# A change to a kernel

A Trainium2 kernel in Tile. Each change is traced through the code before it is run; then its result is given, and at the end why.

## The inputs

From the reference program:

~~~python
D_MODEL = 1024
BATCH = 1
SEQ = 1024
DEPTH = 1
PLE_DIM = 256
NSA_HEADS = 8
NSA_KV_GROUPS = 2
NSA_REP = NSA_HEADS // NSA_KV_GROUPS
NSA_HEAD_DIM = 64
NSA_WIDTH = NSA_HEADS * NSA_HEAD_DIM
CMP_BLOCK = 32
CMP_STRIDE = 16
SEL_BLOCK = 64
N_SEL = 16
WINDOW = 512
SEL_Q_CHUNK = 16
MLA_HEADS = 8
Q_LORA = 256
KV_LORA = 128
QK_NOPE = 64
QK_ROPE = 32
V_DIM = 64
MLA_WIDTH = MLA_HEADS * V_DIM
ROPE_THETA = 10000.0
MAX_POS_OFFSET = 4096
D_FF = 2816
CONV_WIDTH = 3
Q_BLOCK = 128
EPS = 1e-6
NEG = -1e30
BIG = 1e9
IN_SIZES = (NSA_WIDTH, 6 * NSA_KV_GROUPS * NSA_HEAD_DIM, 3 * NSA_HEADS, Q_LORA, KV_LORA, QK_ROPE, 2 * D_MODEL)
N_IN = NSA_WIDTH + 6 * NSA_KV_GROUPS * NSA_HEAD_DIM + 3 * NSA_HEADS + Q_LORA + KV_LORA + QK_ROPE + 2 * D_MODEL
kernel_name = 'hybrid_nsa_mla_gated_convffn_ple'
~~~

The reference program's inputs, by name, type and shape:

~~~text
x: float32 [1, 1024, 1024]
p: float32 [1, 1, 1024, 256]
positions: int32 [1, 1024]
g_pre_mix: float32 [1, 1024]
w_in: float32 [1, 1024, 3768]
nsa_pos_k: float32 [1, 32, 64]
nsa_pos_v: float32 [1, 32, 64]
nsa_ck_w1: float32 [1, 2048, 64]
nsa_ck_b1: float32 [1, 64]
nsa_ck_w2: float32 [1, 64, 64]
nsa_cv_w1: float32 [1, 2048, 64]
nsa_cv_b1: float32 [1, 64]
nsa_cv_w2: float32 [1, 64, 64]
mla_g_q: float32 [1, 256]
mla_w_uq: float32 [1, 256, 768]
mla_g_kv: float32 [1, 128]
mla_w_ukv: float32 [1, 128, 1024]
w_br_nsa: float32 [1, 512, 1024]
w_br_mla: float32 [1, 512, 1024]
w_o: float32 [1, 1024, 1024]
g_post_mix: float32 [1, 1024]
g_pre_ffn: float32 [1, 1024]
w_up: float32 [1, 1024, 5632]
w_conv: float32 [1, 3, 5632]
b_conv: float32 [1, 5632]
w_down: float32 [1, 2816, 1024]
g_post_ffn: float32 [1, 1024]
w_ple: float32 [1, 256, 1024]
w_ple_gate: float32 [1, 1024, 1024]
g_ple: float32 [1, 1024]
~~~

## The kernel

This version passes the check below. Parts that the changes do not touch are left out, as marked.

~~~python
import math
from contextlib import ExitStack
import concourse.bass as bass
import concourse.tile as tile
from concourse import mybir
from concourse._compat import with_exitstack
F32 = mybir.dt.float32
F32R = mybir.dt.float32r
BF = mybir.dt.bfloat16
AF = mybir.ActivationFunctionType
OP = mybir.AluOpType
AX = mybir.AxisListType
PSUM = bass.MemoryType.PSUM
DRAM = bass.MemoryType.DRAM
T = 1024
D = 1024
NT = T // 128
NK = D // 128
EPS = 1e-6
NEG = -1e30
FF = 2816
NF = FF // 128
N_IN = 3768
INV_FREQ = [1.0, 0.5623413324356079, 0.3162277638912201, 0.17782793939113617,
            0.10000000149011612, 0.05623413249850273, 0.03162277489900589,
            0.017782794311642647, 0.009999999776482582, 0.005623413249850273,
            0.003162277629598975, 0.0017782794311642647, 0.0010000000474974513,
            0.000562341301701963, 0.0003162277571391314, 0.00017782794020604342]
def dap(t, off, dims):
    return bass.AP(tensor=t.tensor, offset=t.offset + off, ap=[list(d) for d in dims])
def f32(a):
    return a.bitcast(F32)
class Item:
# ... lines 34 to 40 stand in the diff
        self.items, self.n_load, self.n_split, self.pos = [], 0, 0, 0
        self.parts = None
        self.part_bufs = 2
    def add(self, item):
        self.items.append(item)
        return item
    def _load(self):
# ... lines 48 to 54 stand in the diff
        shape = [int(n) for n in it.src.shape[1:]]
        if len(shape) == 2:
            dst = dst.rearrange("p (a b) -> p a b", b=shape[1])
        if len(shape) == 3:
            dst = dst.rearrange("p (a b c) -> p a b c", b=shape[1], c=shape[2])
            for j in range(shape[1]):
                self.nc.sync.dma_start(dst[:, :, j], it.src[:, :, j])
# ... lines 62 to 68 stand in the diff
        it = self.items[self.n_split]
        raw = it.raw[:it.parts, :it.cols]
        if it.custom:
            if it.alloc is None:
                return False
            it.alloc(raw)
        elif it.alloc is None and self.parts is None:
            return False
        else:
            if it.alloc is not None:
                hi, lo = it.alloc()
            else:
                hi = self.parts([128, 1024], F32R, "whi", bufs=self.part_bufs)
                lo = self.parts([128, 1024], F32R, "wlo", bufs=self.part_bufs)
                hi, lo = hi[:it.parts, :it.cols], lo[:it.parts, :it.cols]
            nc.scalar.activation(hi, raw, AF.Copy)
            nc.vector.tensor_sub(lo, raw, f32(hi))
            it.hl = (hi, lo)
        self.n_split += 1
        return True
    def splits(self, upto):
        while self.n_split < min(upto, len(self.items)):
            self.loads()
# ... lines 92 to 99 stand in the diff
        self.loads()
    def get(self, ahead=1):
        i = self.pos
        self.splits(i + 1)
        self.pos += 1
        self.splits(i + 1 + ahead)
        return self.items[i].hl
def attend(units, fills):
    t, start = 0.0, []
    for u in units:
        start.append(t)
        t += len(u.T)
    start.append(t)
    ev, last = [], -20.0
    for k, u in enumerate(units):
        lo = start[k - u.back + 1] if k >= u.back else -20.0
        lo = max(lo, last, start[k] - 24.0)
        if u.after is not None:
            lo = max(lo, start[k - 1] + u.after)
        last = max(start[k] - 8.0, lo + 1.0)
        if u.hook is not None:
            ev.append((start[k] + u.at, -1, u.hook))
        for j, f in enumerate(u.S):
            ev.append((lo + (last - lo) * (j + 0.5) / len(u.S), 0, f))
        for j, fs in enumerate(u.T):
            for d, f in enumerate(fs):
                ev.append((start[k] + j + d * 1.0, 1 + len(fs) - d, f))
    for a, da, b, db, fs in fills:
        t0, t1 = start[a] + da, start[b] + db
        for j, f in enumerate(fs):
            ev.append((t0 + (t1 - t0) * (j + 0.5) / len(fs), 9, f))
    for _, _, f in sorted(ev, key=lambda e: e[:2]):
        f()
@with_exitstack
def tile_hybrid_layer(ctx: ExitStack, tc: tile.TileContext, x, p, positions, g_pre_mix, w_in,
                      nsa_pos_k, nsa_pos_v, nsa_ck_w1, nsa_ck_b1, nsa_ck_w2, nsa_cv_w1, nsa_cv_b1,
                      nsa_cv_w2, mla_g_q, mla_w_uq, mla_g_kv, mla_w_ukv, w_br_nsa, w_br_mla, w_o,
                      g_post_mix, g_pre_ffn, w_up, w_conv, b_conv, w_down, g_post_ffn, w_ple,
                      w_ple_gate, g_ple, out):
    nc = tc.nc
    class Pool:
        def __init__(self, name, **kw):
            self.es = ExitStack()
            if kw.get("space") is not DRAM:
                kw.setdefault("reuse_waits", "tile")
            self.pool = self.es.enter_context(tc.tile_pool(name=name, bufs=1, **kw))
        def __call__(self, shape, dt, name, bufs=1):
# ... lines 147 to 152 left out
    W = Weights(nc, wpool, 3)
    def mm3(ps, lh, ll, rh, rl, start, stop, more=False):
        nc.tensor.matmul(ps, lh, rh, start=start, stop=False, skip_group_check=more)
        nc.tensor.matmul(ps, lh, rl, start=False, stop=False, skip_group_check=more)
        nc.tensor.matmul(ps, ll, rh, start=False, stop=stop, skip_group_check=more)
    def split_evac(hi, lo, ps):
        nc.scalar.activation(hi, ps, AF.Copy)
        nc.vector.tensor_sub(lo, ps, f32(hi))
    def split_pool(hi, lo, src, g=1):
        nc.scalar.activation(hi, src, AF.Copy)
        (nc.gpsimd if g else nc.vector).tensor_tensor(lo, src, f32(hi), op=OP.subtract)
    def bcast_row(t, n):
        return dap(t, 0, [[0, 128], [1, n]])
    ident = consts([128, 128], F32, "ident")
    nc.gpsimd.memset(ident, 1.0)
    nc.gpsimd.affine_select(ident, ident, pattern=[[1, 128]], compare_op=OP.is_equal, fill=0.0,
                            base=0, channel_multiplier=-1)
    identb = consts([128, 128], BF, "identb")
    nc.gpsimd.tensor_copy(identb, ident)
    mdiag = consts([128, 128], BF, "mdiag")
    nc.gpsimd.memset(mdiag, 0.0)
    nc.gpsimd.affine_select(mdiag, mdiag, pattern=[[-1, 128]], compare_op=OP.is_ge, fill=NEG,
                            base=0, channel_multiplier=1)
    mfar = consts([128, 128], BF, "mfar")
    nc.gpsimd.memset(mfar, 0.0)
    nc.gpsimd.affine_select(mfar, mfar, pattern=[[1, 128]], compare_op=OP.is_ge, fill=NEG,
                            base=-1, channel_multiplier=-1)
    mcmp = consts([128, NT, 64], BF, "mcmp")
    nc.gpsimd.memset(mcmp, 0.0)
    nc.gpsimd.affine_select(mcmp, mcmp, pattern=[[128, NT], [-16, 64]], compare_op=OP.is_ge,
                            fill=NEG, base=-31, channel_multiplier=1)
    stat = consts([128, 64], F32, "stat")
    gates = consts([128, NT, 24], F32, "gates")
    wcT = consts([128, 4, 2 * NF], F32, "wcT")
    mhalf = consts([128, 2], F32, "mhalf")
    nc.gpsimd.memset(mhalf, -0.5)
    def rsqrt(st):
        nc.gpsimd.tensor_scalar(st, st, EPS, None, op0=OP.add)
        nc.gpsimd.tensor_tensor(st, st, mhalf[:, :int(st.shape[1])], op=OP.pow)
    def in_cols(c0, n=128):
        return dap(w_in, c0, [[N_IN, 128], [128 * N_IN, NK], [1, n]])
    items1 = [W.add(Item(dap(w_in, 1280 + 2 * c * 128 * N_IN, [[N_IN, 128], [128 * N_IN, 2], [1, 440]]),
                         880, custom=True)) for c in range(4)]
    W.add(Item(in_cols(1720), 1024))
    uq_items = [W.add(Item(dap(mla_w_uq, k * 128 * 768, [[768, 128], [1, 768]]), 768, custom=True))
                for k in range(2)]
    ukv_item = W.add(Item(dap(mla_w_ukv, 0, [[1024, 128], [1, 1024]]), 1024, custom=True))
    NM = 3
    for c0 in [1720 + 128 * m for m in range(1, NM)] + [512, 640, 768, 1024]:
        W.add(Item(in_cols(c0), 1024))
    for c in range(2):
        W.add(Item(dap(w_in, 896 + 4 * c * 128 * N_IN,
                       [[N_IN, 128], [128 * N_IN, 4], [256, 2], [1, 128]]), 1024))
    for c0 in [0, 128, 256, 384] + [1720 + 128 * m for m in range(NM, 16)]:
        W.add(Item(in_cols(c0), 1024))
# ... lines 208 to 216 stand in the diff
        chunks.append(range(n, n + size))
        n += size
    assert n == NF
    down_items = [[[W.add(Item(dap(w_down, f * 128 * D, [[D, 128], [1, D]]), D, custom=True)),
                    W.add(Item(g_d[f][:, :], T, custom=True))] for f in fs] for fs in chunks]
    wpg_items = [W.add(Item(dap(w_ple_gate, k * 128 * D, [[D, 128], [1, D]]), D, custom=True)) for k in range(NK)]
    ple_items = [W.add(Item(dap(w_ple, k * 128 * D, [[D, 128], [1, D]]), D, custom=True)) for k in range(2)]
    def into(hi, lo):
        return lambda raw: split_evac(hi, lo, raw)
    def take(items):
        W.splits(W.pos + len(items))
        W.pos += len(items)
    gm_d = dram([16, 128, T], F32, "gm_d")
    x2_d = dram([NT, 128, D], F32, "x2_d")
    q_d = dram([8, 2, 96, T], F32, "q_d")
    k_d = dram([4, 2, 128, T], F32, "k_d")
    kr_d = dram([2, 32, T], F32, "kr_d")
    v_d = dram([8, NT, 128, 128], F32, "v_d")
    ps1 = Pool("ps1", space=PSUM)
    def bank():
        return ps1([128, 512], F32, "pT", bufs=3)
    def two_banks():
        return ps1([128, 2, 512], F32, "sc", bufs=2)
    hp = Pool("hp", side="right")
    hh, hl = [None, None], [None, None]
    for c in (1, 0):
        hh[c], hl[c] = hp([128, NK, 512], F32R, f"hh{c}"), hp([128, NK, 512], F32R, f"hl{c}")
    def tok(a, k, t):
        return a[t // 4][:, k, (t % 4) * 128:(t % 4 + 1) * 128]
    W.parts = Pool("wparts", side="right")
    gmp = Pool("gmp", side="right")
    a0 = Pool("a0", side="right")
    cth, ctl = a0([128, 3, T], F32R, "cth"), a0([128, 3, T], F32R, "ctl")
    a1 = Pool("a1", side="right")
    gpm = a1([128, D], F32, "gpm")
    w1h, w1l = a1([128, NK, 440], F32R, "w1h"), a1([128, NK, 440], F32R, "w1l")
    xts = {}
    def load_x(t):
        xts[t] = a1([128, D], F32, "xt", bufs=5)
        nc.sync.dma_start(xts[t], x[0, t * 128:(t + 1) * 128, :])
    posi = a1([8, 128], mybir.dt.int32, "posi")
    gqk = a1([128, 384], F32, "gqk")
    load_x(0)
    nc.sync.dma_start(posi, dap(positions, 0, [[128, 8], [1, 128]]))
    nc.sync.dma_start(gpm, bcast_row(g_pre_mix, D))
    W.loads()
    W.fetch(items1[3], a1, "xt", 5)
# ... lines 264 to 268 left out
    for c, it in enumerate(items1):
        it.alloc = (lambda c: lambda raw: split_evac(
            w1h[:, 2 * c:2 * c + 2], w1l[:, 2 * c:2 * c + 2],
            raw.rearrange("p (a b) -> p a b", b=440)))(c)
    def prep(t):
# ... lines 274 to 277 left out
        ps = two_banks().rearrange("p a (b m) -> p (a b) m", m=128)
        ts = slice((t % 4) * 128, (t % 4 + 1) * 128)
        n = NK if t else 4
        for b in range(0, NK, n):
            cs = slice(b * 128, (b + n) * 128)
# ... lines 283 to 286 left out
            split_evac(hh[t // 4][:, b:b + n, ts], hl[t // 4][:, b:b + n, ts], ps[:, b:b + n])
# ... lines 288 to 292 left out
        ps = bank()
# ... lines 294 to 305 left out
    for i, f in enumerate(INV_FREQ):
# ... lines 307 to 311 left out
    nc.vector.tensor_scalar(kk, ang, 1.0 / (2.0 * math.pi), 12582912.0, op0=OP.mult, op1=OP.add)
    nc.vector.tensor_scalar(kk, kk, 12582912.0, None, op0=OP.subtract)
# ... lines 314 to 316 left out
    for c in (c1, c2, c3):
        nc.vector.scalar_tensor_tensor(ang, kk, -c, ang, op0=OP.mult, op1=OP.add)
# ... lines 319 to 322 left out
    nc.vector.tensor_scalar(kk, kk, -1.0, 0.5 * math.pi, op0=OP.mult, op1=OP.add)
# ... lines 324 to 328 left out
    def tok1(t):
        ps = bank()
        for k in range(NK):
            mm3(ps[:, :440], tok(hh, k, t), tok(hl, k, t), w1h[:, k], w1l[:, k], k == 0, k == NK - 1)
# ... lines 333 to 352 left out
    def tok1_tr(t):
        ts = slice(t * 128, (t + 1) * 128)
        ps = bank().rearrange("p (a b) -> p a b", b=128)
# ... lines 356 to 362 left out
    def fproj2(evacs):
        wts = [[a.rearrange("p (k m) -> p k m", m=128) for a in W.get(ahead=int(j == 0))]
               for j in range(len(evacs))]
        for c in range(2):
            cs = slice(c * 512, (c + 1) * 512)
            for (wh, wl), evac in zip(wts, evacs):
                ps = bank()
                for k in range(NK):
                    mm3(ps, wh[:, k], wl[:, k], hh[c][:, k], hl[c][:, k], k == 0, k == NK - 1)
# ... lines 372 to 374 left out
    def merge_evac(m):
        hold = {}
        def run(c, cs, ps):
            if c == 0:
                hold["t"] = gmp([128, T], F32, "gms", bufs=2)
# ... lines 380 to 396 left out
    def ukv_split(raw):
        r = raw.rearrange("p (h s d) -> p s h d", s=2, d=64)
        split_evac(wkh, wkl, r[:, 0])
        split_evac(wvh, wvl, r[:, 1])
    for k, it in enumerate(uq_items):
        it.alloc = into(wuh[:, k], wul[:, k])
    ukv_item.alloc = ukv_split
    take(uq_items + [ukv_item])
    def mla_q(t):
        ts = slice(t * 128, (t + 1) * 128)
        qm = a2([128, 8, 96], F32, "qm", bufs=2)
        for hf in range(2):
            ps = bank()
            hs = slice(hf * 384, (hf + 1) * 384)
# ... lines 411 to 425 left out
    def mla_qt(t, qm):
        ts = slice(t * 128, (t + 1) * 128)
        ps = two_banks().rearrange("p a (b m) -> p (a b) m", m=128)
# ... lines 429 to 433 left out
    def mla_v(t):
        ts = slice(t * 128, (t + 1) * 128)
        ps = bank()
# ... lines 437 to 441 left out
    def mla_k(pr, c):
        cs = slice(c * 512, (c + 1) * 512)
        ps = bank()
        wh, wl = (w[:, 2 * pr:2 * pr + 2].rearrange("p h d -> p (h d)") for w in (wkh, wkl))
# ... lines 446 to 448 left out
        nc.sync.dma_start(k_d[pr].rearrange("n p t -> p n t")[:, :, cs], f32(kx))
# ... lines 450 to 462 left out
    KA = [[kv([128, T], F32R, f"KA{b}{g}") for g in range(2)] for b in range(2)]
    KB = [[kv([128, T], F32R, f"KB{b}{g}") for g in range(2)] for b in range(2)]
# ... lines 465 to 472 left out
    kcT = [cp([128, T], F32, f"kcT{n}") for n in range(2)]
    for n in range(2):
        fproj(lambda c, cs, ps, n=n: nc.scalar.activation(kcT[n][:, cs], ps, AF.Copy))
    kbs, w1s, b1s = [], [], []
    def cmp_build(n):
# ... lines 478 to 483 left out
        nc.scalar.dma_start(w1t, dap(w1, 0, [[64, 128], [128 * 64, 16], [1, 64]]))
# ... lines 485 to 487 left out
        nc.scalar.dma_start(b1t, dap(b1, 0, [[1, 64], [1, 1]]))
        ps = bank()
# ... lines 490 to 493 left out
        for g in range(2):
            for par in range(2):
                src = kcT[n][g * 64:(g + 1) * 64, :]
                src = bass.AP(tensor=src.tensor, offset=src.offset + par,
                              ap=[list(src.ap[0]), [2, 16], [16, 63]])
                pp = posT[g * 64:(g + 1) * 64, par:32:2]
                nc.vector.tensor_tensor(kb[par * 64:(par + 1) * 64, :, g * 63:(g + 1) * 63], src,
                                        pp[:, :, None].to_broadcast([64, 16, 63]), op=OP.add)
        kbs.append(kb), w1s.append(w1t), b1s.append(b1t)
    def cmp_mm(n):
        ps = bank()
# ... lines 505 to 508 left out
        ps = bank()
# ... lines 510 to 518 left out
    def k_evac(b):
        def run(c, cs, ps):
            for g in range(2):
                gs = slice(g * 64, (g + 1) * 64)
# ... lines 523 to 526 left out
    jrow = cp([1, T], F32, "jrow")
    nc.gpsimd.iota(jrow, pattern=[[1, T]], base=0, channel_multiplier=0, allow_small_or_imprecise_dtypes=True)
    for b in range(2):
# ... lines 530 to 537 left out
        nc.gpsimd.tensor_scalar(KBc[b][0:1, :], jrow[:, 0:64], 16.0, 31.0, op0=OP.mult, op1=OP.add)
# ... lines 539 to 551 left out
    w2 = [[a.rearrange("p (k m) -> p k m", m=256) for a in W.get(ahead=1 - j)] for j in range(2)]
    for t in range(NT):
        ps = bank()
        for k in range(NK):
            mm3(ps[:, :256], tok(hh, k, t), tok(hl, k, t), w2[k // 4][0][:, k % 4], w2[k // 4][1][:, k % 4],
                k == 0, k == NK - 1)
# ... lines 558 to 561 left out
    def q_evac(f):
        def run(c, cs, ps):
            for s in range(2):
                h = 2 * f + s
                hs = slice(s * 64, (s + 1) * 64)
                nc.scalar.activation(QA[c][0:64, h], ps[hs], AF.Copy, scale=0.125)
                nc.vector.scalar_tensor_tensor(QA[c][64:128, h], ps[hs], 0.125, f32(QA[c][0:64, h]),
                                               op0=OP.mult, op1=OP.subtract)
# ... lines 570 to 593 left out
    def q_form(i, g):
        qb = QB[i % 2][g]
        if i < 6:
            nc.gpsimd.tensor_tensor(qb[32:33], f32(qb[32:33]), inc[32:33, g, :, None].to_broadcast([1, 4, 128]),
                                    op=OP.add)
        nc.gpsimd.tensor_scalar(qb[64:128], f32(q_part(0, 64, i, slice(4 * g, 4 * g + 4))),
# ... lines 600 to 603 left out
        hook, at, after = None, 0.0, None
    def segments(n):
        return [(0, 256)] if n == 128 else [(0, n)] if n <= 512 else [(0, n // 2), (n // 2, n // 2)]
    def row_max(u, r, ps, n):
        segs = segments(n)
        src = ps[:, :len(segs), :min(segs[0][1], n)]
        nc.vector.tensor_reduce(u.nm[:, r:r + 1], src, axis=AX.XY, op=OP.max, negate=True)
        return src
    def row_exp(u, r, dst, src):
        nc.scalar.activation(dst.rearrange("p (a b) -> p a b", b=int(src.shape[2])), src,
# ... lines 614 to 618 left out
    def front(u, key, cols, a, m=128):
# ... lines 620 to 622 left out
        tq = PL["tq"]
# ... lines 624 to 627 left out
    def back(u, key, oT, v, a, first, last):
        ph, pl = u.hold.pop(key)
        nc.tensor.matmul(oT[:, a:], v, ph, start=first, stop=False)
# ... lines 631 to 634 left out
    def nsa_unit(i, g, b):
# ... lines 636 to 642 left out
        def c_step():
# ... lines 644 to 652 left out
            nc.vector.tensor_tensor(pc, ps, mx[:, :, None].to_broadcast([128, 4, 64]),
                                    op=OP.subtract)
            nc.scalar.activation(pc, pc, AF.Exp)
            nc.vector.tensor_reduce(sums, pc, axis=AX.X, op=OP.add)
# ... lines 657 to 661 left out
        def s_step(r):
            def run():
                if r == 0:
                    P_tag[0] ^= b == 1
                    P = hp([128, 4, T], F32, "hl0" if b == 2 else ("hl1", "hh1")[P_tag[0]])
# ... lines 667 to 669 left out
                for si, (o, w) in enumerate(segs):
# ... lines 671 to 676 left out
                for si, (o, w) in enumerate(segs):
                    nc.tensor.matmul(ps[:, si, :w], q_part(0, 128, i, 4 * g + r), KA[b - 1][g][:, k0 + o:k0 + o + w],
                                     start=False, stop=True)
                src = row_max(u, r, ps, n)
                pv = u.P[r][:, :n]
                row_exp(u, r, pv, src)
# ... lines 683 to 686 left out
        def s_group(r0, n_r):
            rs = range(r0, r0 + n_r)
            def run():
# ... lines 690 to 692 left out
                for r in rs:
# ... lines 694 to 697 left out
                    else:
                        u.P[r] = PL["pS"]([128, 512], F32, "pS", bufs=6)
# ... lines 700 to 702 left out
                for j in range(n_r // 2):
                    pair = (j, j + n_r // 2)
                    for r in pair:
                        nc.tensor.matmul(ps[:, r, :w], qb[:, r0 + r], KB[b - 1][g][:, :w], start=True, stop=False)
                    for r in pair:
                        nc.tensor.matmul(ps[:, r, n - 128:n], identb, mdiag, start=False, stop=False)
                    for r in pair:
# ... lines 710 to 722 left out
        if b == 0:
            u.S = [c_step]
        elif i >= 4:
            u.S = [s_step(r) for r in range(4)]
        else:
            n_r = 2 if i > 1 else 4
            u.S = [s_group(r, n_r) for r in range(0, 4, n_r)]
        if b == 1:
            u.S.insert(0, lambda: q_form(i, g))
# ... lines 732 to 743 left out
        def o_out():
# ... lines 745 to 747 left out
            tq = PL["tq"]
# ... lines 749 to 755 left out
            lt = slice((i % 4) * 128, (i % 4 + 1) * 128)
            split_pool(*(a[:, 2 * g:2 * g + 2, lt] for a in on[i // 4]), osum)
        u.back = 6 if b == 1 and i >= 4 else 3
        u.T = [(t_front(j), t_back(j)) for j in ([0] if b == 0 else range(n // 128))]
# ... lines 760 to 763 left out
    PL = {"pS": None}
    visits = [(0, 0, 1)] + [(h, 1, 1) for h in range(1, 8)] + [(h, 0, 0) for h in range(1, 8)]
    def mla_load(v):
        h, q0_, full = visits[v]
        n = T if full else 512
        qs = slice(512 * q0_, n)
        if v < 2:
            st[v] = hp([128, 4, T], F32R, ("hh1", "hl1")[v])
            nc.sync.dma_start(f32(st[v][64:96, 2:4]), kr_d.rearrange("n p t -> p n t"))
        tl = st[v % 2]
        vm = PL["vm"]([128, NT, 128], F32R, "vm", bufs=2)
# ... lines 775 to 779 left out
    def mla_unit(v, qd):
# ... lines 781 to 784 left out
        def s_step(i):
            def run():
# ... lines 787 to 793 left out
                isl = slice(i * 128, (i + 1) * 128)
                n = (i + 1) * 128
                if i < 4:
                    u.P[i] = PL["pS"]([128, 512], F32, "pS", bufs=6)
                else:
                    u.P[i] = PL["pL"]([128, T], F32, "pL", bufs=7)
                segs = segments(n)
                ps = two_banks()
                for si, (o, w) in enumerate(segs):
                    ks = slice(o, o + w)
                    nc.tensor.matmul(ps[:, si, :w], qh[:, isl], kl[:, ks], start=True, stop=False)
                    nc.tensor.matmul(ps[:, si, :w], ql[:, isl], kh[:, ks], start=False, stop=False)
# ... lines 806 to 808 left out
                    nc.tensor.matmul(ps[:, si, :w], qh[:, isl], kh[:, ks], start=False, stop=True)
                src = row_max(u, r, ps, n)
                pv = u.P[i][:, :n]
                row_exp(u, r, pv, src)
                nc.gpsimd.tensor_scalar(pv, pv, u.sums[:, r:r + 1], 1.0, op0=OP.mult, op1=OP.mult)
            return run
        u.S = [s_step(i) for i in range(i0, i0 + 4)]
        def t_front(kb):
            return lambda: front(u, kb, lambda r: u.P[i0 + r][:, kb * 128:(kb + 1) * 128], max(kb - i0, 0))
        def t_back(kb):
            def run():
# ... lines 820 to 823 left out
                if last:
                    tq = PL["tq"]
                    tmp = tq([64, 4, 128], F32, "otmp")
                    nc.scalar.activation(tmp, u.oT[64:128], AF.Copy)
                    hs = slice(h % 2 * 64, h % 2 * 64 + 64)
# ... lines 829 to 833 left out
        u.T = [(t_front(kb), t_back(kb)) for kb in range(i0 + 4)]
        return u
    def merges_14_15(c):
        for (wh, wl), gms in zip(mw, mg):
            ps = bank()
            for k in range(NK):
                mm3(ps, wh[:, k], wl[:, k], hh[c][:, k], hl[c][:, k], k == 0, k == NK - 1)
            nc.scalar.activation(gms[:, c * 512:c * 512 + 512], ps, AF.Sigmoid if c else AF.Copy)
    def last_merges():
# ... lines 843 to 846 left out
        W.parts.close()
        W.parts = None
        PL["tq"] = Pool("tq", side="right")
        PL["pS"] = Pool("pS", side="right")
    def half_b():
        q1.close()
        PL["vm"] = Pool("vm", side="right")
        PL["dp"] = Pool("dp", side="right")
        mla_load(0)
    def start_c():
# ... lines 857 to 859 left out
        PL["wp"] = Pool("wparts", side="left")
        PL["om"] = Pool("om", side="left")
        for c in (1, 0):
            OM[c] = [PL["om"]([128, 4, 512], F32R, f"om{n}{c}") for n in "hl"]
        PL["pL"] = Pool("cP", side="left")
    mw = [[a.rearrange("p (k m) -> p k m", m=128) for a in W.get(ahead=1 - j)] for j in range(2)]
    mg = [gmp([128, T], F32, "gms", bufs=2) for _ in range(2)]
    merges_14_15(1)
    first, second = nsa_units((7, 6, 5, 4)), nsa_units((3, 2, 1, 0))
    mla = ([mla_unit(0, 0), mla_unit(0, 1)] + [mla_unit(v, 1) for v in range(1, 8)]
           + [mla_unit(v, 0) for v in range(8, 15)])
    first[0].hook, first[0].at = last_merges, -9.0
    second[0].hook, second[0].at = half_b, 1.0 + 0.5
    mla[0].hook, mla[0].at = start_c, 1.0 + 0.5
    mla[1].after = mla[0].at + 0.1
    def half(c):
        return slice(c * 512, (c + 1) * 512)
    for it in br_items:
        it.alloc = lambda: [PL["dp"]([128, 512], F32R, n, bufs=2) for n in ("dh", "dl")]
    mh, ml = {}, {}
    def branch(b, f, c, new_bank):
        src, h = (on, OM)[b], {}
        def step(k):
            def run():
                dp = PL["dp"]
                if k == 0:
                    if b and not f:
                        mh[c], ml[c] = (hp([128, NK, 512], F32R, f"h{n}{1 - c}") for n in "hl")
                    h["g"] = [(dp if c or not b else PL["dq"])([128, 512], F32, f"g{n}", bufs=(1, 2)[n] if c or not b else 2)
# ... lines 889 to 893 left out
                    h["w"] = [a.rearrange("p (k m) -> p k m", m=128) for a in W.get()]
                    h["ps"] = new_bank()
                (wh, wl), ps, g = h["w"], h["ps"], h["g"]
                mm3(ps, wh[:, k], wl[:, k], src[c][0][:, k], src[c][1][:, k], k == 0, k == 3)
                if k < 3:
                    return
                nc.vector.tensor_mul(g[b], g[b], ps)
                if b:
                    (nc.gpsimd if c else nc.vector).tensor_tensor(g[0], g[0], g[1], op=OP.add)
                    split_evac(mh[c][:, f], ml[c][:, f], g[0])
                else:
                    nc.sync.dma_start(gm_d[f][:, half(c)], g[0])
            return run
        return [step(k) for k in range(4)]
    def branches(b, c, new_bank):
        return [s for f in range(NK) for s in branch(b, f, c, new_bank)]
    units = first + second + mla
    nb, nf = len(first), len(first) + len(second)
    def prefetch():
        for j, it in enumerate(wo_items[:4]):
            W.fetch(it, PL["wp"], ("whi", "wlo")[j % 2], 2)
    def end_long():
        PL["pL"].close()
        PL["dq"] = Pool("dq", side="left")
    for it in br_items[24:]:
        it.alloc = lambda: [PL["dq"]([128, 512], F32R, n, bufs=3) for n in ("dh", "dl")]
    lag = 1.0 + 0.5
    attend(units, [(nf + 9, 0.0, nf + 9, 0.1, [prefetch]), (nf + 9, lag, nf + 9, lag, [end_long]),
                   (nb, 3.0, nf, 4.0, branches(0, 1, bank)),
                   (nf, 5.0, nf + 9, 0.0, branches(0, 0, bank)),
                   (nf + 9, 2.0, len(units), 2.0, branches(1, 1, bank))])
    for n in ("dp", "vm", "pS", "tq"):
        PL[n].close()
    wop = Pool("wop", side="right")
    wo = {k: (wop([128, D], F32R, f"woh{k}"), wop([128, D], F32R, f"wol{k}")) for k in range(NK - 1)}
    for k, it in enumerate(wo_items[:7]):
        it.alloc = into(*wo[k]) if k >= 2 else (lambda k: lambda raw: split_pool(*wo[k], raw))(k)
    ps1.close()
    ps2 = Pool("ps2", space=PSUM)
    def big():
        return ps2([128, 2, 512], F32, "big", bufs=3)
    def one():
        return ps2([128, 512], F32, "one", bufs=2)
    for f in branches(1, 0, one):
        f()
# ... lines 939 to 944 stand in the diff
    for j in range(3):
        nc.sync.dma_start(wc_raw[:, j], dap(w_conv, j * 2 * FF, [[128, 2 * NF], [1, 128]]))
    nc.sync.dma_start(wc_raw[:, 3], dap(b_conv, 0, [[128, 2 * NF], [1, 128]]))
    def conv_weights():
        ps = one()
        for j in range(4):
            nc.tensor.transpose(ps[:, j * 44:(j + 1) * 44], wc_raw[:, j], ident[:44, :44])
        nc.vector.tensor_copy(wcT, ps[:, :176].rearrange("p (j f) -> p j f", f=44))
    gpo, gpf = d2([128, D], F32, "gpo"), d2([128, D], F32, "gpf")
    nc.sync.dma_start(gpo, bcast_row(g_post_mix, D))
    nc.sync.dma_start(gpf, bcast_row(g_pre_ffn, D))
    wo[7] = wo7
    wo_items[7].alloc = into(*wo[7])
    take(wo_items)
    def norm_stat(src, junk, n):
        s_ = stat[:, n:n + 1]
# ... lines 961 to 1004 stand in the diff
        c, lt = t // 4, slice(t % 4 * 128, t % 4 * 128 + 128)
        ts = slice(t * 128, (t + 1) * 128)
        xt = d2([128, D], F32, "xt", bufs=2)
        nc.sync.dma_start(xt, x[0, ts, :])
        ps = big()
        for k in range(NK):
            for hf in range(2):
                hs = slice(hf * 512, (hf + 1) * 512)
                mm3(ps[:, hf], mh[c][:, k, lt], ml[c][:, k, lt], wo[k][0][:, hs], wo[k][1][:, hs], k == 0, k == NK - 1)
        yt = d2([128, D], F32, "yt", bufs=2)
        s_ = norm_stat(flat(ps), yt, 32 + t)
        nc.vector.scalar_tensor_tensor(yt, flat(ps), s_, gpo, op0=OP.mult, op1=OP.mult)
        nc.vector.tensor_add(xt, xt, yt)
        nc.sync.dma_start(x2_d[t], xt)
        s_ = norm_stat(xt, yt, 40 + t)
        nc.vector.scalar_tensor_tensor(yt, xt, s_, gpf, op0=OP.mult, op1=OP.mult)
        if t == 5:
# ... lines 1022 to 1028 stand in the diff
    tp = Pool("tp", side="right")
    BB = {n: [tp([128, 4, 512], F32R, n + tag) for tag in "hl"] for n in ("T2", "T3", "T4")}
    BB["B11"] = mh[0][:, lo_k], ml[0][:, lo_k]
    BB["B21"] = mh[0][:, hi_k], ml[0][:, hi_k]
    BB["B22"] = mh[1][:, hi_k], ml[1][:, hi_k]
    BB["B12"] = BB["T1"] = mh[1][:, lo_k], ml[1][:, lo_k]
    takes = dict(P1="B11", P2="B21", P3="B22", P4="T4", P5="T1", P6="T2", P7="T3")
    ep = Pool("ep", side="left")
    CC = [[ep([128, T + 2], F32, f"C{i}{s}") for s in range(2)] for i in range(2)]
    for i in range(2):
# ... lines 1039 to 1045 stand in the diff
            sum_ = W.parts([128, 2, 512], F32, tag, bufs=2)
            for op, b in rest:
                eng.tensor_tensor(sum_, first, b, op=op)
                first = sum_
            return sum_
# ... lines 1051 to 1070 stand in the diff
        wh, wl = WT.pop(n)
        bh, bl = BB[takes[SEQ[n][1]]]
        for k in range(4):
            mm3(ps, wh[:, k], wl[:, k], bh[:, k], bl[:, k], not more and k == 0, k == 3, more)
    def conv_pieces(f, C):
# ... lines 1076 to 1082 stand in the diff
            nc.vector.scalar_tensor_tensor(u[s], C[s][:, 2 - sh:2 - sh + T], wcT[:, 2 - sh, ch:ch + 1], u[s],
                                           op0=OP.mult, op1=OP.add)
        def gelu():
            nc.scalar.activation(u[0], u[0], AF.Gelu_apprx_tanh)
# ... lines 1087 to 1095 stand in the diff
            for h, name in enumerate((("B11", "B21"), ("B12", "B22"))[c]):
                (wh, wl), (bh, bl) = W0[s][h], BB[name]
                for k in range(4):
                    mm3(X[s][:, c], wh[:, k], wl[:, k], bh[:, k], bl[:, k], h == k == 0, h == 1 and k == 3)
                if c == 0:
                    prep(2 * s + h)
    for s in range(2):
        nc.scalar.activation(CC[0][s][:, 2:], flat(X[s]), AF.Copy)
    t_blocks()
    pieces = conv_pieces(0, CC[0])
    for f in range(1, NF):
        C = CC[f % 2]
        X = big()
        for s in range(7):
            n = 7 * (f - 1) + s
            pr = SEQ[n][1]
            if pr == "P1":
                product(X[:, 0], n)
            elif pr == "P2":
                product(X[:, 0], n, more=True)
            elif pr == "P5":
                product(X[:, 1], n)
            elif pr == "P3" and f > 1:
                product(X[:, 1], n, more=True)
            elif pr == "P3":
                first = one()
                product(first, n)
            elif pr == "P6":
                six = one()
                product(six, n)
            elif pr == "P7":
                seven = one()
                product(seven, n)
# ... lines 1129 to 1134 stand in the diff
                e1 = ep([128, 512], F32, "e1")
                nc.scalar.activation(e1, X[:, 0], AF.Copy)
            elif pr == "P2":
                nc.scalar.activation(C[0][:, low], X[:, 0], AF.Copy)
            elif pr == "P3" and f > 1:
                nc.vector.tensor_tensor(C[0][:, high], X[:, 1], U2, op=OP.add)
            elif pr == "P3":
                e3 = ep([128, 512], F32, "U3")
                nc.scalar.activation(e3, first, AF.Copy)
            elif pr == "P6":
                U2 = ep([128, 512], F32, "U2")
                nc.vector.tensor_tensor(U2, six, e1, op=OP.add)
                if f == 1:
                    nc.vector.tensor_tensor(C[0][:, high], X[:, 1], U2, op=OP.add)
                    nc.vector.tensor_tensor(C[0][:, high], C[0][:, high], e3, op=OP.add)
            elif pr == "P7":
                U3 = ep([128, 512], F32, "U3")
                nc.vector.tensor_tensor(U3, seven, U2, op=OP.add)
                nc.vector.tensor_tensor(C[1][:, high], X[:, 1], U3, op=OP.add)
            elif pr == "P4":
                nc.vector.tensor_tensor(C[1][:, low], seven, U2, op=OP.add)
        pieces = conv_pieces(f, C)
    for runs in pieces:
        for run in runs:
            run()
    for pl in (ep, ring, tp, hp):
        pl.close()
    yp = Pool("yp", side="left")
    yacc = yp([128, NT, D], F32, "yacc")
    gA = Pool("gA", side="left")
    gB = Pool("gB", side="right")
    for c, its in enumerate(down_items):
        pool, bufs = (W.parts, 2) if c == 0 else (gA, 3) if c % 2 else (gB, 4)
        for it_w, it_g in its:
            if c == 0:
                make = [(lambda: (W.parts([128, D], F32R, "whi", bufs=2), W.parts([128, D], F32R, "wlo", bufs=2)))] * 2
            else:
                make = [(lambda pool=pool, bufs=bufs, w=w: (pool([128, D], F32R, w + "h", bufs=bufs),
                                                            pool([128, D], F32R, w + "l", bufs=bufs))) for w in "dg"]
            for it, m in zip((it_w, it_g), make):
                def run(raw, it=it, m=m):
                    it.hl = m()
                    split_evac(*it.hl, raw)
                it.alloc = run
    def down(c, per_tile):
        ops = [[W.get(ahead=0) for _ in range(2)] for _ in chunks[c]]
        for t in range(NT):
            ts = slice(t * 128, (t + 1) * 128)
            ps = big()
            for hf in range(2):
                hs = slice(hf * 512, (hf + 1) * 512)
                for j, ((wh, wl), (gh, gl)) in enumerate(ops):
                    mm3(ps[:, hf], gh[:, ts], gl[:, ts], wh[:, hs], wl[:, hs], j == 0, j == len(ops) - 1)
            if c == 0:
                nc.scalar.activation(yacc[:, t], flat(ps), AF.Copy)
            else:
                nc.vector.tensor_add(yacc[:, t], yacc[:, t], flat(ps))
            per_tile(t)
    for c in range(len(chunks) - 1):
        m = 2 * len(chunks[c + 1])
        down(c, lambda t: W.splits(W.pos + (t + 1) * m // NT))
    gB.close()
    wgp = Pool("wgp", side="right")
    wg = [(wgp([128, D], F32R, f"wgh{k}"), wgp([128, D], F32R, f"wgl{k}")) for k in range(6)]
    fp = Pool("fp", side="right")
    gfo, gpl = fp([128, D], F32, "gfo"), fp([128, D], F32, "gpl")
    nc.sync.dma_start(gfo, bcast_row(g_post_ffn, D))
    nc.sync.dma_start(gpl, bcast_row(g_ple, D))
    for k in (6, 7):
        wg.append((W.parts([128, D], F32R, "whi", bufs=2), W.parts([128, D], F32R, "wlo", bufs=2)))
    for k, it in enumerate(wpg_items):
        it.alloc = into(*wg[k])
# ... lines 1207 to 1210 left out
    def fprep(t):
# ... lines 1212 to 1216 left out
        xh, xl = fp([128, NK, 128], F32R, "xh", bufs=2), fp([128, NK, 128], F32R, "xl", bufs=2)
# ... lines 1218 to 1228 left out
    pth, ptl = pp([128, 2, T], F32R, "pth"), pp([128, 2, T], F32R, "ptl")
    for k, it in enumerate(ple_items):
        it.alloc = into(wlh[:, k], wll[:, k])
    take(ple_items)
    def ple_in(t):
        ps = one().rearrange("p (a b) -> p a b", b=128)
        for k in range(2):
            nc.tensor.transpose(ps[:, k], praw[:, t, k * 128:(k + 1) * 128], ident)
        ts = slice(t * 128, (t + 1) * 128)
# ... lines 1238 to 1241 left out
    for t in range(NT):
        ts = slice(t * 128, (t + 1) * 128)
        xh, xl = X3T.pop(t)
        last = t == NT - 1
        pe, ps = big(), big()
        def ple_mm():
            for hf in range(2):
                hs = slice(hf * 512, (hf + 1) * 512)
                for k in range(2):
                    mm3(pe[:, hf], pth[:, k, ts], ptl[:, k, ts], wlh[:, k, hs], wll[:, k, hs], k == 0, k == 1)
        def gate_mm(k, hf):
            hs = slice(hf * 512, (hf + 1) * 512)
            mm3(ps[:, hf], xh[:, k], xl[:, k], wg[k][0][:, hs], wg[k][1][:, hs], k == 0, k == NK - 1)
# ... lines 1255 to 1259 left out
        if not last:
            for k in range(NK):
# ... lines 1262 to 1275 left out
        else:
            s3 = stat[:, 61:64]
            parts = [slice(0, 512), slice(512, 768), slice(768, D)]
            for n, hs in enumerate(parts):
                for k in range(NK):
                    mm3(flat(ps)[:, hs], xh[:, k], xl[:, k], wg[k][0][:, hs], wg[k][1][:, hs], k == 0, k == NK - 1)
# ... lines 1282 to 1286 left out
            nc.vector.tensor_reduce(s3[:, 0:1], s3, axis=AX.X, op=OP.add)
            s_ = s3[:, 0:1]
            rsqrt(s_)
            for hs in (slice(0, 512), slice(512, D)):
                nc.vector.scalar_tensor_tensor(X3[t][:, hs], gt[:, hs], s_, X3[t][:, hs], op0=OP.mult, op1=OP.add)
                nc.sync.dma_start(out[0, ts, hs], X3[t][:, hs])
    for pl in (pp, yp, W.parts, fp, wgp, ps2, dram, wpool, consts):
        pl.close()
_INS = ['x', 'p', 'positions', 'g_pre_mix', 'w_in', 'nsa_pos_k', 'nsa_pos_v', 'nsa_ck_w1', 'nsa_ck_b1',
        'nsa_ck_w2', 'nsa_cv_w1', 'nsa_cv_b1', 'nsa_cv_w2', 'mla_g_q', 'mla_w_uq', 'mla_g_kv', 'mla_w_ukv',
        'w_br_nsa', 'w_br_mla', 'w_o', 'g_post_mix', 'g_pre_ffn', 'w_up', 'w_conv', 'b_conv', 'w_down',
        'g_post_ffn', 'w_ple', 'w_ple_gate', 'g_ple']
_OUTS = [((1, 1024, 1024), 'float32')]
def kernel(**inputs):
# ... lines 1301 to 1309 left out
    for i, (shape, dtype) in enumerate(_OUTS):
        dt = mybir.dt.from_np(np.dtype(dtype))
        args.append(nc.dram_tensor(f"out_{i}_dram", shape, dt, kind="ExternalOutput").ap())
# ... lines 1313 to 1316 left out
~~~

## The check

Each version is built for the chip and then run in the instruction-level simulator with its race detector on. The run must end, and the outputs must be finite and agree with the reference within bounds. A version can fail by a data race, a semaphore race, a deadlock, NaN or inf, wrong values, a read of memory that it has not written, or a refusal by the build. The simulator fills memory that was never written with NaN and refuses most reads of bytes that still belong to an earlier tile. Tile gives a tile its slot at its first write; tiles of one tag take their slots in the order in which the code first writes them, while other ready work may be reordered; a deadlock over slots is found when the kernel is built.

## Change 1, to the kernel above

~~~diff
--- before.py
+++ after.py
@@ -34,7 +34,8 @@
     def __init__(self, src, cols, parts=128, alloc=None, custom=False):
         self.src, self.cols, self.parts = src, cols, parts
         self.alloc, self.custom = alloc, custom
-        self.raw = self.hl = None
+        self.raw = self.hl = self.home = None
+        self.ahead = 0
 class Weights:
     def __init__(self, nc, pool, raw_bufs):
         self.nc, self.pool, self.raw_bufs = nc, pool, raw_bufs
@@ -48,7 +49,7 @@
         it = self.items[self.n_load]
         self.n_load += 1
         if it.raw is None:
-            self.fetch(it, self.pool, "wraw", self.raw_bufs)
+            self.fetch(it, *(it.home or (self.pool, "wraw", self.raw_bufs)))
     def fetch(self, it, pool, tag, bufs):
         it.raw = pool([128, 1024], F32, tag, bufs=bufs)
         dst = it.raw[:it.parts, :it.cols]
@@ -62,7 +63,9 @@
         else:
             self.nc.sync.dma_start(dst, it.src)
     def loads(self):
-        while self.n_load < len(self.items) and self.n_load < self.n_split + self.raw_bufs:
+        while self.n_load < len(self.items):
+            if self.n_load >= self.n_split + self.raw_bufs + self.items[self.n_load].ahead:
+                break
             self._load()
     def _split(self):
         nc = self.nc
@@ -92,8 +95,6 @@
             if not self._split():
                 break
         self.loads()
-    def raw(self, j=0):
-        return self.items[self.n_split + j].raw[:128, :1024].rearrange("p (k m) -> p k m", m=128)
     def done(self):
         self.n_split += 1
         self.pos += 1
@@ -208,9 +209,8 @@
     br_items = [W.add(Item(dap(w, f * 128, [[D, 128], [128 * D, 4], [1, 128]]), 512))
                 for w in (w_br_nsa, w_br_mla) for _ in range(2) for f in range(NK)]
     wo_items = [W.add(Item(dap(w_o, k * 128 * D, [[D, 128], [1, D]]), D, custom=True)) for k in range(NK)]
-    for f in range(NF):
-        for off in (0, FF):
-            W.add(Item(dap(w_up, off + f * 128, [[2 * FF, 128], [128 * 2 * FF, NK], [1, 128]]), 1024, custom=True))
+    up_pairs = [[W.add(Item(dap(w_up, off + f * 128, [[2 * FF, 128], [128 * 2 * FF, NK], [1, 128]]), 1024, custom=True))
+                 for off in (0, FF)] for f in range(NF)]
     g_d = [dram([128, T], F32, f"g_d{f}") for f in range(NF)]
     chunks, n = [], 0
     for size in (1, 2, 3, 3, 3, 3, 4, 3):
@@ -939,6 +939,9 @@
     for pl in (PL["dq"], PL["om"]):
         pl.close()
     ring = Pool("ring", side="left")
+    for i, it in enumerate(it for its in up_pairs for it in its):
+        it.ahead = int(i > 2)
+        it.home = (ring, "wraw", 1) if i % 4 == 3 else None
     wo7 = PL["wp"]([128, D], F32R, "whi", bufs=2), PL["wp"]([128, D], F32R, "wlo", bufs=2)
     d2 = Pool("d2", side="left")
     wc_raw = d2([2 * NF, 4, 128], F32, "wc_raw")
@@ -961,44 +964,54 @@
         nc.scalar.activation(junk, src, AF.Square, scale=1.0 / 32.0, accum_out=s_)
         rsqrt(s_)
         return s_
-    def transposed(src, hi, lo):
+    T1 = []
+    def transposed(src, hi, lo, lt=None):
         for b in range(2):
             ps = one().rearrange("p (a b) -> p a b", b=128)
             for j in range(4):
                 k = b * 4 + j
                 nc.tensor.transpose(ps[:, j], src[:, k * 128:(k + 1) * 128], ident)
             split_evac(hi[:, 4 * b:4 * b + 4], lo[:, 4 * b:4 * b + 4], ps)
+            if lt is None or b:
+                continue
+            if not T1:
+                T1.extend(PL["wp"]([128, 2, 512], F32, tag, bufs=2) for tag in ("whi", "wlo"))
+            for j in range(2):
+                ks = slice(2 * j, 2 * j + 2)
+                nc.vector.tensor_tensor(T1[j][:, :, lt], f32(mh[1][:, ks, lt]), ps[:, ks], op=OP.subtract)
+                nc.vector.tensor_tensor(T1[j][:, :, lt], T1[j][:, :, lt], f32(ml[1][:, ks, lt]), op=OP.add)
     def flat(ps):
         return ps.rearrange("p a b -> p (a b)")
     lo_k, hi_k = slice(0, 4), slice(4, 8)
     block = dict(P1="A11", P2="A12", P3="S4", P4="A22", P5="S1", P6="S2", P7="S3")
     SEQ = [(f, p, block[p]) for f in range(1, NF)
-           for p in (("P1", "P6", "P5", "P7", "P2", "P3", "P4") if f > 1 else ("P1", "P2", "P3", "P5", "P6", "P7", "P4"))]
+           for p in (("P1", "P6", "P7", "P5", "P2", "P4", "P3") if f > 1 else ("P1", "P2", "P3", "P5", "P6", "P7", "P4"))]
     WT, SS = {}, {}
     RING = 4
     def halves(src):
         hl = [ring([128, 4, 128], F32R, tag, bufs=RING) for tag in ("rh", "rl")]
         split_evac(*hl, src)
         return hl
+    def pair(f):
+        return [it.raw.rearrange("p (k m) -> p k m", m=128) for it in up_pairs[f]]
+    def block_sum(f, i):
+        a, v = pair(f)
+        out_ = SS[f, i] = ring([128, 4, 128], F32, f"S{i}")
+        first, second, op = ((v[:, lo_k], v[:, hi_k], OP.add), (SS.get((f, 0)), a[:, lo_k], OP.subtract),
+                             (a[:, lo_k], v[:, lo_k], OP.subtract), (a[:, hi_k], SS.get((f, 1)), OP.subtract))[i]
+        nc.vector.tensor_tensor(out_, first, second, op=op)
     def prep(n):
         if n >= len(SEQ):
             return
         f, _, name = SEQ[n]
-        a, v = (W.raw(0), W.raw(1)) if name != "A22" else (None, W.raw(0))
-        if f not in SS:
-            SS.clear()
-            S = SS[f] = [ring([128, 4, 128], F32, f"S{i}") for i in range(4)]
-            nc.vector.tensor_tensor(S[0], v[:, lo_k], v[:, hi_k], op=OP.add)
-            nc.vector.tensor_tensor(S[1], S[0], a[:, lo_k], op=OP.subtract)
-            nc.gpsimd.tensor_tensor(S[2], a[:, lo_k], v[:, lo_k], op=OP.subtract)
-            nc.gpsimd.tensor_tensor(S[3], a[:, hi_k], S[1], op=OP.subtract)
-        WT[n] = halves(SS[f][int(name[1]) - 1] if name[0] == "S" else
+        a, v = pair(f)
+        WT[n] = halves(SS[f, int(name[1]) - 1] if name[0] == "S" else
                        a[:, lo_k] if name == "A11" else a[:, hi_k] if name == "A12" else v[:, hi_k])
         if name in ("A12", "A22"):
             W.done()
     W0 = {}
     def prep0(s):
-        raw = W.raw()
+        raw = pair(0)[s]
         W0[s] = halves(raw[:, lo_k]), halves(raw[:, hi_k])
         W.done()
     for t in (4, 5, 6, 7, 0, 1, 2, 3):
@@ -1022,7 +1035,7 @@
             conv_weights()
         if t in (1, 2):
             prep0(t - 1)
-        transposed(yt, mh[c][:, :, lt], ml[c][:, :, lt])
+        transposed(yt, mh[c][:, :, lt], ml[c][:, :, lt], None if c else lt)
     for pl in (d2, wop):
         pl.close()
     W.parts = PL["wp"]
@@ -1039,7 +1052,7 @@
         for s in range(2):
             nc.gpsimd.memset(CC[i][s][:, :2], 0.0)
     def t_blocks():
-        parts, t1, t2, b21 = [slice(0, 2), slice(2, 4)], {}, {}, {}
+        parts, t1, t2, b21 = [slice(0, 2), slice(2, 4)], T1, {}, {}
         def of(n, ks):
             return [f32(b[:, ks]) for b in BB[n]]
         def total(eng, tag, first, *rest):
@@ -1051,20 +1064,18 @@
         def put(n, ks, src):
             split_evac(BB[n][0][:, ks], BB[n][1][:, ks], src)
         for j, ks in enumerate(parts):
-            b21[j] = ep([128, 2, 512], F32, f"u{j}")
+            b21[j] = ep([128, 2, 512], F32, "u", bufs=3)
             nc.gpsimd.tensor_tensor(b21[j], *of("B21", ks), op=OP.add)
         for j, ks in enumerate(parts):
-            (b11h, b11l), (b12h, b12l) = of("B11", ks), of("B12", ks)
-            t1[j] = total(nc.vector, "whi", b12h, (OP.subtract, b11h), (OP.add, b12l), (OP.subtract, b11l))
             put("T1", ks, t1[j])
         for j, ks in enumerate(parts):
             b22h, b22l = of("B22", ks)
-            t2[j] = total(nc.vector, "wlo", b22h, (OP.subtract, t1[j]), (OP.add, b22l))
+            t2[j] = total(nc.vector, ("whi", "wlo")[j], b22h, (OP.subtract, t1[j]), (OP.add, b22l))
             put("T2", ks, t2[j])
             nc.gpsimd.tensor_tensor(b21[j], b21[j], t2[j], op=OP.subtract)
         for j, ks in enumerate(parts):
             b11h, b11l = of("B11", ks)
-            put("T3", ks, total(nc.vector, "whi", t2[j], (OP.subtract, b11h), (OP.subtract, b11l)))
+            put("T3", ks, total(nc.vector, ("whi", "wlo")[j], t2[j], (OP.subtract, b11h), (OP.subtract, b11l)))
         for j, ks in enumerate(parts):
             put("T4", ks, b21[j])
     def product(ps, n, more=False):
@@ -1076,7 +1087,7 @@
         u = {}
         def ident_(s):
             ch = s * NF + f
-            u[s] = ep([128, T], F32, f"u{s}")
+            u[s] = ep([128, T], F32, "u", bufs=3)
             nc.scalar.activation(u[s], C[s][:, 2:], AF.Identity, scale=wcT[:, 2, ch:ch + 1], bias=wcT[:, 3, ch:ch + 1])
         def tap(s, sh):
             ch = s * NF + f
@@ -1087,9 +1098,11 @@
         def out_():
             nc.vector.tensor_mul(u[1], u[0], u[1])
             nc.sync.dma_start(g_d[f][:, :], u[1])
-        return [[lambda: ident_(0), lambda: tap(0, 1)], [lambda: tap(0, 2), gelu, lambda: ident_(1)],
-                [lambda: tap(1, 1)], [], [lambda: tap(1, 2)], [out_], []]
+        return [[lambda: ident_(0), lambda: tap(0, 1)], [lambda: tap(0, 2), gelu], [lambda: ident_(1)],
+                [lambda: tap(1, 1)], [lambda: tap(1, 2)], [out_], []]
     low, high = slice(2, 514), slice(514, 1026)
+    for i in range(4):
+        block_sum(1, i)
     X = [big(), big()]
     for c in (1, 0):
         for s in range(2):
@@ -1129,6 +1142,8 @@
             else:
                 product(seven, n, more=True)
             prep(n + RING)
+            if s < 4 and f + 1 < NF:
+                block_sum(f + 1, s)
             for run in pieces[s]:
                 run()
             if pr == "P1":
~~~

### Trace

1. The diff, in order.
 - `Item` gains `home` and `ahead`. `_load` fetches into `it.home` or the default `(pool, "wraw", 3)`. `loads()` adds the item's `ahead` to the window.
 - `W.raw` is removed, and `up_pairs` names the 44 w_up items.
 - After `ring` opens, `ahead = int(i > 2)`, and `home = (ring, "wraw", 1)` for i % 4 == 3.
 - `transposed` takes `lt` and fills T1, two [128,2,512] F32 tiles under `PL["wp"]` tags whi and wlo.
 - SEQ order for f > 1 becomes P1 P6 P7 P5 P2 P4 P3.
 - `block_sum` makes S0..S3 one at a time, on VectorE, one trip early.
 - `t_blocks` uses T1. Tags u0/u1 become "u" with bufs=3. Conv pieces move.

2. Load window. Is an item's `raw` set when `pair(f)` reads it? Up items are numbered i = 2f + s. Before the up phase n_split equals the index of up item 0 once `take(wo_items)` has run. The condition is n_load < n_split + 3 + ahead. With n_split = 0 (relative), items 0, 1, 2 load; item 3 has ahead 1, so 3 < 4 loads too. So items 0..3 are loaded once `loads()` runs at n_split = 0. Every later item has ahead 1, so the window is four: n_split..n_split+3.
 - Could up items load before `home` is set? At that hunk n_split is at most wo_items[7], whose alloc is set later, so the window without ahead ends at wo7 + 2, which is up item 1. Items 0 and 1 have home None anyway. Item 3 cannot load early.

3. Slots of wraw. Home None items are i % 4 in {0,1,2}, through 3 slots of `wpool`; i % 4 == 3 goes through one slot of `ring`. The window holds four consecutive items, one per residue class, so three are in wraw and one in ring. Item n+4 loads after item n is done. In the pool order 0,1,2,4,5,6,8..., item 4 takes the slot of item 0 and item 5 that of item 1. The earlier wo items rotate before them in order. Down items after up have ahead 0 and home None: with n_split = 40 the window 43 + 0 admits up 43 (ahead 1) and then item 44 needs 44 < n_split + 3, so n_split = 42. Then 44 takes the slot of 40, and 45 at n_split 43 takes that of 41. Every tile is retired first.

4. Is an item's last read issued before its slot is refilled? `done` fires in `prep` for "A12" (P2) and "A22" (P4). The first done must belong to a and the second to v, by order only.
 - For f > 1: P1 (A11), P6, P7, P5, P2 (A12, done), P4 (A22, done), P3 (S4, after both). At P3, `pair(f)` only builds views; WT comes from SS[f, 3], which was computed earlier. For f = 1: P2 second, P4 last. A12 done frees a while v remains.
 - `pair(f)` calls `it.raw.rearrange` on a freed tile at P3 or for f = 1 P3..P7, which only makes a view and is no instruction.

5. When does `block_sum(f+1, s)` run, and is a still unfreed there? In trip f at step s, prep(n+4) runs first, with n = 7(f-1)+s. For s = 0, 1, 2, n+4 = positions 4, 5, 6 of f; for s = 3, position 0 of f+1. In f ≥ 2, position 4 is P2 (done a_f) and position 5 P4 (done v_f). block_sum(f+1, 0) at s = 0 reads v_{f+1}, item 2f+3. After done at s = 0, n_split = 2f+1, window to 2f+4, so 2f+3 is loaded: it was so at n_split = 2f already. a_{f+1} = 2f+2 is loaded. In trip f = 1: P2 is position 1, prepared at prep(1) before the loop; at s = 0 n_split = 3, window 3..6; items 4 and 5 are loaded. At s = 2, position 6 is P4 and done. Good.
 - SS availability: S1 needs SS[f+1,0], made one step before; S3 needs SS[f+1,1]. prep at s = 3 is P1 (A11) of f+1, then block_sum 3. prep at s = 4 is position 1, P6 = S2 index 1, made at s = 1. s = 5: P7 = S3 index 2, made at s = 2. s = 6: P5 = S1 index 0. Next trip s = 2: P3 = S4 index 3. For f+1 the earliest next f+2 sums begin at next-trip s = 0.

6. The S tags have bufs=1. Does new S{i} overwrite an old value still to be read? In trip f, block_sum(f+1, 3) is issued at s = 3 after prep of P3 of f at s = 2, so S3's last read precedes. block_sum(f+1, 0) at s = 0: S0 of f was read by P5, prepared at s = 6 of trip f-1, and by block_sum(f,1). S1 of f: read by P6 (s = 4 of f-1) and block_sum(f,3). S2: P7 at s = 5. For f ≥ 2 all are clear.
 - f = 1 order P1, P2, P3, P5, P6, P7, P4: before the loop preps 0..3 make P1, P2, P3(S4), P5(S1 → index 0). At s = 0 prep(4) = P6, index 1, then block_sum(2,0) writes S0: index 0 was read at prep 3. At s = 1 prep(5) = P7, index 2; block_sum(2,1) writes S1, read at prep 4. s = 2: prep P4; block_sum(2,2) writes S2, read at prep 5. s = 3: S3 was read at prep 2. All reads precede.

7. Where do preps 0..3 run? Inside the `for c in (1, 0)` loop at c == 0: prep(2s+h), after `block_sum(1, i)` for i in 0..3. Those read items 2 and 3, needing n_split ≥ 0: loaded. a_1 is item 2, v_1 item 3. prep0 did two dones, so n_split = 2, window 2..5, and item 4's slot is that of item 0, freed after its `halves`. The ring rotation: W0 takes 4 rh/rl buffers; prep(0) needs one released from W0. At c == 0, s = 0, h = 0 the W0[0][0] products have been issued before prep(0). Order matches.
 - prep0 is called at t = 1, 2 with pair(0)[0] and [1]: are these loaded by then? After take(wo_items) `splits` ends with `loads()`, n_split at up 0, so items 0..3 load, item 3 into ring. Yes.

8. T1 tiles under wp whi/wlo with bufs=2. wo7 took one whi and one wlo. Prefetch of wo_items[:4] put raw data in whi/wlo twice each (item 0 whi, 1 wlo, 2 whi, 3 wlo); both slots per tag are used. wo7 reuses slot 0 and T1 slot 1, both after splits of raws 0..3, which take(wo_items) issued. T1 is first written at t = 0 (c = 0), while wo7 lives on until t = 3. wo7 in one slot and T1 in the other coexist. Size: wp tile [128,1024] F32 equals [128,2,512] F32, 4096 bytes. Fits.

9. T1 values. t order is 4..7, then 0..3. For c = 0 `lt` covers columns of local tokens; mh[1] k 0..3 at lt was written at t = 4..7, earlier. T1 = B12 − B11: `f32(mh[1][:, ks, lt]) − ps + ml[1]`. The old code is b12h − b11h + b12l − b11l, but the code subtracts the old B11 sum; ps = h + l. Sign is mh[1] − ps: formula agrees. ks for j = 0 is 0..1, j = 1 is 2..3; `ps[:, ks]` with b = 0 covers k 0..3. Good. But is mh[1] the normalized output of second-half tokens at k 0..3, i.e. B12? BB["B12"] = mh[1][:, lo_k]. Yes.
 - Does writing T1 at lt read mh[1] after something overwrites it? BB["T1"] put is in t_blocks, later. But mh[c] is also the matmul input for the w_o projection: at c = 0 it reads mh[0], and mh[1] already holds normalized output. Is there a delay between the two? Lines for t = 4..7 write mh[1] at transposed before t = 0. In order.
 - Operands: one PSUM input, one SBUF F32 input, output SBUF. Legal for VectorE. ScalarE and VectorE both read ps: Tile serializes same-bank pairs.

10. t_blocks totals. After T1 in whi and wlo (one slot each), `W.parts = PL["wp"]` gives T2[0] in whi, T2[1] in wlo, taking the other slot (wo7's, dead since t = 3's matmul). T3[0] total in whi next: takes T1[0]'s slot, T3[1] takes T1[1]'s slot in wlo.
 - T1[0] last read: put T1 and total of T2[0]. Both are issued before T3. T2[0] is read by T3[0] as `first`, which is live in the other slot. `total` allocates sum_ once, then updates in place. No cycle. Then down items take whi/wlo with bufs=2, after these reads.
 - put T1 overwrites mh[1] lo_k, which is B12: where is B12 still needed? X for c = 1 reads name "B12" in the f = 0 products, before `t_blocks()` is called. T1 was computed before too.

11. Tag "u" bufs=3 on ep. b21[0], b21[1] take slots 0, 1. Then conv(0): u[0] slot 2, u[1] takes slot 0 after `put("T4", 0, b21[0])`, issued in t_blocks. b21 is [128,2,512] = T F32, same size. Next trips: u0 of f takes slot of u1/u0 two pairs earlier: order b0 b1 u0 u1 u0' u1' ...; u0' takes b1's slot, u1' takes the slot of u0, whose last reader is out_ at s = 5 of the previous trip. u1' is made at s = 2, after. u1 is released by the DMA. No cycle, since here each old tile's last access is issued before the new tile's first write.

12. Conv pieces hold lambdas at index 0..6; ident_(1) moves to s = 2, tap(1,1) s = 3, tap(1,2) s = 4, out_ s = 5. gelu at s = 1 follows tap(0,2). u[1] is made at s = 2 before tap(1,1). C buffer: pieces of f−1 read CC[(f−1)%2], while trip f writes CC[f%2], whose readers (pieces of f−2) ran in trip f−1. Good.

13. SEQ with the evacuations: P1 → X[:,0], e1 copy; P6 → six, U2 = six + e1; P7 → seven, U3 = seven + U2; then `C[1][:, high] = X[:,1] + U3` is inside the P7 branch as printed. In the old order P5 came before P7, so X[:,1] held P5. New order: P7 precedes P5. The next step follows this to its end.

14. Is X[:, 1] written before that read? For f = 2, `X = big()` is a new tile. s = 0: P1 writes X[:, 0]. s = 1: P6 writes `six`. s = 2: P7 writes `seven`, then the P7 branch runs `nc.vector.tensor_tensor(C[1][:, high], X[:, 1], U3, op=OP.add)`. The only write by then is to X[:, 0]; `product(X[:, 1], n)` belongs to P5, at s = 3. No hunk moves that add, and the P5 step has no evacuation. At f = 1 the order P5, P6, P7 still holds, so the first trip is sound. At f = 2 the tile takes one of three big slots (X pair of f = 0 and X of f = 1 come before), so its second bank holds an earlier tile's words, which the new tile never wrote. The read thus meets bytes still belonging to that tile. Were it let through, the upper half of C[1] would miss P5 altogether.

15. P4 before P3: P4 reads `seven + U2` into C[1] low, and P3 adds to X[:, 1] after P5 and reads with U2. Both have their operands.

16. Weighing: loads, sums, T1 and tags close. The read in step 14 comes in program order before any write of its bank, so no schedule avoids it, from f = 2 on. The forecast is a refused read of another tile's bytes; wrong values would come only behind it.

Verdict before the run: it reads memory that it has not written, or goes out of bounds (chance of passing: 3 in 100).

### Result

The version read memory that it had not written, or went out of bounds.

~~~text
RuntimeError: Attempt to read data for psum tensor big_10302 (id: 637) accessed memory that's potentially conflicting with
  - big_10000 (line 148, id: 631)
~~~

## Trying a fix

Step 14 already found this. In trip f = 2, `big_10302` (id 637) fits the new `X`, whose second bank is unwritten, and `big_10000` (id 631) the earlier holder of its slot, likely `X[0]` of f = 0. A repair must keep the new order and delay the `C[1]` high add until P5.

~~~diff
--- before.py
+++ after.py
@@ -1166,4 +1166,7 @@
                 U3 = ep([128, 512], F32, "U3")
                 nc.vector.tensor_tensor(U3, seven, U2, op=OP.add)
+                if f == 1:
+                    nc.vector.tensor_tensor(C[1][:, high], X[:, 1], U3, op=OP.add)
+            elif pr == "P5" and f > 1:
                 nc.vector.tensor_tensor(C[1][:, high], X[:, 1], U3, op=OP.add)
             elif pr == "P4":
~~~

From f = 2 on, the add now follows P5 and still precedes P3, which accumulates into the same bank; `U3` is ready from P7. Trip f = 1 keeps its add at P7, after P5. No tile or slot is added, and `C[1]` is complete before the next trip's pieces read it. What remains is a fault hidden behind the refused read, in the rotating sums, T1 or the loads, but their traced orders hold. Chance of passing: 90 in 100.

The patched version passed the check.

The pass confirms that the read of `X[:, 1]` was the fault and, in the simulator, that nothing else stops this version; it was not run on a chip. The patch cures the fault: the add stays at P7 for f = 1 and follows P5 from f = 2 on. The new order in `SEQ` stays whole, and only the add moves one step later. No other printed branch reads a bank before its product.

## Why change 1 failed

Most reads of a tile need its own write earlier in program order; Tile orders conflicting accesses as the code issues them and cannot move a read behind a write to the same bytes that comes later. The rule comes from the code's order and the message.

Before the change, P5 stood before P7 in every trip, so the add in the P7 branch found P5 in its bank.

A chip (not run) would be harmed too: by the code, the upper half of `C[1]` would get stale words and never P5.

The trace in hindsight. Step 14 decided it, from the order noted in step 13, and both hold.

Step 8 errs in one detail: `take(wo_items)` did not issue the split of raw 0, because the last `W.get()` of `branches(1, 0, one)` looks one item ahead and splits `wo_items[0]` before it. The split still precedes `wo7` and T1, so the slots are safe. Step 11 is loose on one point: `u[0]` of f takes the slot of `u[1]` of f - 2, but `u[1]` of f takes that of `u[0]` of f - 1, as its own example shows.

Recounted: the load window (items 0 to 3, then 44 at n_split 42), the S reads and the conv pieces hold, and so do the conclusions on the "u" slots and the whi/wlo turns.

The patched version keeps these parts unchanged, so its pass settles the doubts on loads, block sums, T1 and tags for the simulator only. The trace named no second fault, and the run showed none.

To carry over. When a change reorders a list of steps that a loop dispatches by name, check for each branch that everything it reads, each bank of a PSUM tile included, was written earlier in the same step or by a step that now comes earlier, in the first trip and in the later trips where the order differs.
